# A change to a kernel

A Trainium2 kernel in raw Bass. Each change is traced through the code before it is run; then its result is given, and at the end why.

## The inputs

From the reference program:

~~~python
D_MODEL = 1024
BATCH = 1
SEQ = 1024
DEPTH = 2
DEC_BATCH = 8
DEC_SEQ = 8
PAST_LEN = 2048
PAGE_SIZE = 128
N_A_LAYERS = DEPTH // 2
N_B_LAYERS = DEPTH - N_A_LAYERS
A_HEADS = 8
A_DQK = D_MODEL // 16
A_DV = D_MODEL // A_HEADS
A_CHUNK = 64
A_F_BIAS_LO = 3.0
A_F_BIAS_HI = 6.0
B_HEADS = 8
B_D_NOPE = 128
B_D_ROPE = 64
B_D_V = 128
B_KV_RANK = D_MODEL // 4
B_Q_RANK = D_MODEL // 2
Q_BLOCK = 128
ROPE_THETA = 10000.0
ATTN_SCALE = (B_D_NOPE + B_D_ROPE) ** -0.5
N_EXPERTS = 16
N_GROUPS = 4
EXPERTS_PER_GROUP = N_EXPERTS // N_GROUPS
TOP_K = 2
D_EXPERT = D_MODEL // 2
MOE_BLOCK = 128
ALPHA = (2 * DEPTH) ** 0.25
BETA = (8 * DEPTH) ** -0.25
EPS = 1e-6
kernel_name = 'yoco_mlstm_mla_grouped_moe_decoder_step'
f32 = jnp.float32
~~~

The reference program's inputs, by name, type and shape:

~~~text
x_prompt: float32 [1, 1024, 1024]
x_sample: float32 [8, 8, 1024]
cache_latent: float32 [160, 128, 256]
cache_krope: float32 [160, 128, 64]
page_table: int32 [8, 16]
state_C: float32 [1, 8, 8, 64, 128]
state_n: float32 [1, 8, 8, 64]
state_m: float32 [1, 8, 8]
c_prompt: float32 [1, 1024]
c_sample: float32 [8, 1024]
ada_w: float32 [2, 1024, 6144]
ada_b: float32 [2, 6144]
ln_g: float32 [2, 2, 1024]
ln_b: float32 [2, 2, 1024]
a_w_in: float32 [1, 1024, 3088]
a_b_gates: float32 [1, 16]
a_norm_g: float32 [1, 1024]
a_w_out: float32 [1, 1024, 1024]
b_w_kv_a: float32 [1024, 320]
b_kv_norm_g: float32 [256]
b_w_uk: float32 [256, 8, 128]
b_w_uv: float32 [256, 8, 128]
b_w_dq: float32 [1, 1024, 512]
b_q_norm_g: float32 [1, 512]
b_w_uq: float32 [1, 512, 1536]
b_w_o: float32 [1, 1024, 1024]
router_w: float32 [1024, 16]
router_b: float32 [16]
e_w_gate: float32 [2, 16, 1024, 512]
e_w_up: float32 [2, 16, 1024, 512]
e_w_down: float32 [2, 16, 512, 1024]
~~~

## The kernel

This version passes the check below. Parts that the changes do not touch are left out, as marked.

~~~python
from contextlib import ExitStack
import math
import numpy as np
import concourse.bass as bass
from concourse import mybir
F32 = mybir.dt.float32
F32R = mybir.dt.float32r
I32 = mybir.dt.int32
ALU = mybir.AluOpType
ACT = mybir.ActivationFunctionType
AX = mybir.AxisListType.X
P = 128
D = 1024
KD = D // P
HALF = 512
SEQ = 1024
BATCHES, STEPS = 8, 8
NSAMP = BATCHES * STEPS
N = SEQ + NSAMP
PT = SEQ // P
TILES = PT + 1
# ... lines 22 to 33 left out
KVW = 2 * PAGE + PAGE + KVR
E, GROUPS, PER = 16, 4, 4
# ... lines 36 to 42 stand in the diff
SCALE = float(NOPE + ROPE) ** -0.5
NEG = -1.0e30
# ... lines 45 to 47 left out
def rows_of(t):
    return NSAMP if t is TILES - 1 else P
def load_mods(eng, g, dst, layer, which, sample, sem):
    at = (layer * 6 + which) * D
    if not sample:
        eng.dma_start(dst[:, :], g.mods[0:1, at:at + D].broadcast_to([P, D])).then_inc(sem, 16)
# ... lines 54 to 57 left out
def keep_warm(T, g, dst, n):
    for _ in range(n):
        T.matmul(dst, g.ident[:], g.ident[:], start=True, stop=True, skip_group_check=True)
def stage_front(nc, g):
    CHUNKS = A_IN // HALF
    PIECE = 4 * HALF
    RING = 3
    with nc.cleanup_on_exit(), ExitStack() as ctx:
        def sb(n, s, d=F32):
            return ctx.enter_context(nc.sbuf_tensor(f"in_{n}", s, d))
        def sem(n):
            return nc.alloc_semaphore(f"in_{n}")
# ... lines 70 to 91 left out
        psG = ctx.enter_context(nc.psum_tensor("in_psG", [P, 2, HALF], F32))
        psA = ctx.enter_context(nc.psum_tensor("in_psA", [P, HALF], F32))
        s_gw, s_gh, s_T, s_xT, s_h, s_hh, s_hl, s_hi, s_lo, s_mm, s_ev, s_gm, s_ge, s_gt, s_gc = (sem(x) for x in (
# ... lines 95 to 97 left out
        s_x = [sem(f"x_loaded{j}") for j in range(5)]
# ... lines 99 to 101 left out
        s_st = [sem("stored_even"), sem("stored_odd"), sem("stored_sample")]
# ... lines 103 to 114 left out
        at = [g.x_at + 6 * D * 4, mods_at]
# ... lines 116 to 156 left out
        def _(sp):
# ... lines 158 to 186 left out
            def spread(dst, src):
# ... lines 188 to 196 left out
            for c in range(CHUNKS):
                for t in range(TILES):
                    n, slot = rows_of(t), t % 2 if t < PT else 2
# ... lines 200 to 726 left out
def stage_mlstm(nc, g):
    ORDER = (0, PT) + tuple(range(1, PT))
    LAST = len(ORDER) - 1
    S = ORDER.index(PT)
    with nc.cleanup_on_exit(), ExitStack() as ctx:
        def sb(n, s, d=F32):
            return ctx.enter_context(nc.sbuf_tensor(f"m_{n}", s, d))
        def sem(n):
            return nc.alloc_semaphore(f"m_{n}")
# ... lines 736 to 770 left out
        psY = ctx.enter_context(nc.psum_tensor("m_psY", [P, 4, P], F32))
# ... lines 772 to 779 left out
        s_cs, s_st, s_dec = sem("state_loaded"), sem("states_stored"), sem("state_decayed")
        s_rows, s_mean, s_ss, s_dev = (sem(x) for x in ("norm_rows_loaded", "out_mean", "out_squares", "out_deviation"))
        s_kz, s_kwz = sem("batch_keys_zeroed"), sem("keys_by_batch")
        s_w = [sem(f"out_w_loaded{k}") for k in range(KD)]
        s_ng, s_side, s_hi, s_lo, s_mh, s_ml, s_out = (sem(x) for x in (
            "out_norm_loaded", "out_side_loaded", "out_w_upper", "out_w_lower", "mix_upper", "mix_lower", "tile_projected"))
# ... lines 786 to 1231 left out
        def _(v):
# ... lines 1233 to 1248 left out
            def weigh(i):
                s = i % 2
                v.wait_ge(s_sel, i + 1)
                v.wait_ge(s_S, i + 1)
                for b in range(2):
                    V.tensor_tensor(ex[:, s, b:H:2, :], ex[:, s, b:H:2, :],
                                    psT[:, b, :].rearrange("p (h s) -> p h s", h=4), ALU.mult)
                v.drain()
                v.sem_inc(s_P, 1)
# ... lines 1258 to 1355 left out
def stage_out_proj(nc, g, layer, weight, x_prompt, x_sample):
    with nc.cleanup_on_exit(), ExitStack() as ctx:
        def sb(n, s, d=F32):
            return ctx.enter_context(nc.sbuf_tensor(f"o{layer}_{n}", s, d))
        def sem(n):
            return nc.alloc_semaphore(f"o{layer}_{n}")
# ... lines 1362 to 1371 left out
        scale, shift = sb("scale", [P, D]), sb("shift", [P, D])
# ... lines 1373 to 1381 left out
        s_eps, s_ss = sem("eps_ready"), sem("squares_summed")
# ... lines 1383 to 1393 left out
        READ = 1 if EARLY else 0
# ... lines 1395 to 1398 left out
        s_hi, s_lo, s_ld, s_gate, s_rw, s_mh, s_ml, s_Y, s_read, s_mean, s_sd, s_h2, s_T, s_hT, s_R, s_done = (
# ... lines 1400 to 1404 left out
        s_sample, s_fill = sem("sample_mods_loaded"), sem("rows_filled")
        s_st = [sem("h2_stored0"), sem("h2_stored1")]
# ... lines 1407 to 1411 left out
        def _(sp):
# ... lines 1413 to 1431 left out
            sp.dma_start(rw[:, :, 0:E], g.router_w.rearrange("(k p) e -> p k e", p=P)).then_inc(s_rw, 16)
# ... lines 1433 to 1438 left out
            for which, dst in ((GATE1, gateS), (SCALE2, scaleS), (SHIFT2, shiftS)):
                load_mods(sp, g, dst, layer, which, True, s_sample)
            for t in range(TILES):
# ... lines 1442 to 1455 stand in the diff
            def project(t, ks):
# ... lines 1457 to 1523 left out
        def _(act):
# ... lines 1525 to 1530 left out
            def deviation(t):
# ... lines 1532 to 1683 left out
def stage_experts(nc, g, layer):
    with nc.cleanup_on_exit(), ExitStack() as ctx:
        def sb(n, s, d=F32):
            return ctx.enter_context(nc.sbuf_tensor(f"e{layer}_{n}", s, d))
        def sem(n):
            return nc.alloc_semaphore(f"e{layer}_{n}")
# ... lines 1690 to 1699 left out
        raw = [raw_gate_up[:, 0, :], raw_gate_up[:, 1, :], raw_down[:]]
# ... lines 1701 to 1707 stand in the diff
        psG = ctx.enter_context(nc.psum_tensor(f"e{layer}_psG", [P, 2, FE], F32))
        psH = ctx.enter_context(nc.psum_tensor(f"e{layer}_psH", [P, FT, P], F32))
        psY = ctx.enter_context(nc.psum_tensor(f"e{layer}_psY", [P, 2, HALF], F32))
# ... lines 1711 to 1714 left out
        s_tok, s_ask, s_x, s_xt, s_xh, s_xl, s_xu = (sem(n) for n in (
            "tokens_ready", "rows_asked", "rows_gathered", "rows_turned", "xT_upper", "xT_lower", "xT_half_used"))
        s_silu, s_hid, s_ht, s_hh, s_hl, s_out, s_st, s_end = (sem(n) for n in (
            "silu_ready", "hidden_ready", "hidden_turned", "hT_upper", "hT_lower", "y_out", "y_stored", "passed"))
        s_ld, s_e, s_oh, s_cnt, s_num, s_tab = (sem(x) for x in (
# ... lines 1720 to 1725 stand in the diff
        def scratch(n, shape, d=F32):
            t = nc.alloc_sbuf_tensor_at(f"e{layer}_{n}", shape, d, offset=at[0])
            at[0] += -(-math.prod(shape[1:]) * 4 // 32) * 32
            return t
        sh3 = [P, TILES, E]
        rb, counts = scratch("bias", [P, E]), scratch("counts", [P, P + TILES])
# ... lines 1732 to 1737 left out
        both, place = scratch("both", [P, TILES + 1, E], F32R), scratch("place", sh3)
        before, every = scratch("before", [P, P], F32R), scratch("every", [P, P], F32R)
        more, least = scratch("more", [P, E, TILES]), scratch("least", [P, E, TILES])
        upto, summed = scratch("upto", [P, E, E]), scratch("summed", [P, E, E])
# ... lines 1742 to 1754 stand in the diff
                                     partf[:, 1, k * TILES + lo:k * TILES + hi].unsqueeze(2).broadcast_to(shape),
                                     ALU.is_equal)
        def slots(eng, body):
            used = table(eng, g.slots_used, 0)
            with eng.Fori(0, SLOTS - 1) as b:
                with eng.If(used > b + 1):
                    body(b)
                with eng.Else():
                    eng.sem_inc(s_end, 1)
        @block.sync
        def _(sp):
# ... lines 1766 to 1768 left out
            def load(z, b):
                with sp.If(table(sp, g.slot_fresh, b) > 0):
                    e = table(sp, g.slot_expert, b) + layer * E
                    sp.wait_ge(s_lo[z], b * PIECES + PIECES)
                    fetch(z, e)
                with sp.Else():
                    sp.wait_ge(s_raw[z], b * 16)
                    sp.sem_inc(s_raw[z], 16)
                sp.drain()
# ... lines 1778 to 1785 left out
            def slot(b):
                load(DOWN, b + 1)
                load(UP, b + 2)
                load(GATE, b + 3)
# ... lines 1790 to 1803 left out
        def _(po):
# ... lines 1805 to 1821 stand in the diff
            def turn_x(b):
                pe.wait_ge(s_x, 16 * b + 16)
# ... lines 1824 to 1851 left out
            def turn_hidden(b):
                pe.wait_ge(s_hid, b + 2)
                for f in range(FT):
                    mm = T.transpose(psH[:, f, :], hid[:, f * P:(f + 1) * P], g.ident[:])
# ... lines 1856 to 1862 stand in the diff
                        mm = piece(psY[:, y2, :], hh, hl, DOWN, c, 1,
                                   lambda k: slice(k * D + y2 * HALF, k * D + (y2 + 1) * HALF))
                mm.then_inc(s_used[DOWN], 1)
            def slot(b):
                pe.wait_ge(s_xl, b * 2 + 2)
                turn_x(b + 1)
                up(b)
                pe.wait_ge(s_silu, b + 1)
                gate(b + 1, 0)
                turn_hidden(b)
                gate(b + 1, 1)
                down(b)
# ... lines 1875 to 1884 left out
            keep_warm(T, g, psG[:, 1, 0:P], 26)
            pe.wait_ge(s_slot, 1)
# ... lines 1887 to 1898 stand in the diff
            slots(pe, slot)
            last = table(pe, g.slots_used, 0) - 1
# ... lines 1901 to 1904 left out
        def _(act):
# ... lines 1906 to 1910 left out
            def renew(z, b, fresh, used, pieces=range(PIECES)):
                with act.If(fresh > 0):
                    act.wait_ge(s_used[z], used)
# ... lines 1914 to 1919 left out
            def silu(b):
                act.wait_ge(s_used[GATE], b + 1)
                S.activation(hid[:], psG[:, 0, :], ACT.Silu).then_inc(s_silu, 1)
            def copy_hidden(b):
                act.wait_ge(s_ht, b + 1)
# ... lines 1925 to 1936 stand in the diff
                if not first:
                    store(b - 1)
                act.wait_ge(s_xt, b + 2)
                act.wait_ge(s_xu, b + 1)
                copy_x(0)
                renew(DOWN, b, now, b + 1, range(2))
                act.wait_ge(s_used[UP], b + 1)
                copy_x(1)
                renew(DOWN, b, now, b + 1, range(2, PIECES))
                copy_hidden(b)
# ... lines 1947 to 1954 stand in the diff
            S.copy(before[:], g.tri[:, 2, :])
# ... lines 1956 to 1962 left out
            copy_x(1)
# ... lines 1964 to 1987 stand in the diff
            V = nc.vector
# ... lines 1989 to 2012 left out
            def slot(b):
                now, soon = (table(v, g.slot_fresh, b + j) for j in range(2))
                renew(GATE, b + 1, soon)
                lower_x(b + 1, 0)
                renew(DOWN, b, now, range(1))
                multiply(b)
                lower_x(b + 1, 1)
                renew(DOWN, b, now, range(1, 3))
                lower_hidden(b)
                renew(DOWN, b, now, range(3, PIECES))
                renew(UP, b + 1, soon)
# ... lines 2024 to 2084 left out
            def weigh():
                V.tensor_tensor(ws[:], g.weight[:, 0, :], g.weight[:, 1, :], ALU.add)
                v.drain()
                V.reciprocal(ws[:], ws[:])
# ... lines 2089 to 2094 stand in the diff
                total = psY[:, 0, TILES * E:(TILES + 1) * E]
                V.tensor_tensor(more[:], total.unsqueeze(2).broadcast_to([P, E, TILES]), least[:], ALU.is_gt)
# ... lines 2097 to 2113 left out
                places = desti[:].rearrange("p k t -> p (k t)")
# ... lines 2115 to 2120 left out
                ids = counts[:, P:P + TILES].unsqueeze(2).broadcast_to([P, TILES, SLOTS])
                V.tensor_tensor(hot_slot[:].rearrange("p k t s -> p (k t) s"),
                                counts[:, 0:SLOTS].unsqueeze(1).broadcast_to(by_slot),
# ... lines 2124 to 2130 stand in the diff
                hot_rows(V, 1, 0, 5).then_inc(s_row, 1)
                hot_rows(V, 1, 5, TILES).then_inc(s_row, 1)
            def tables():
                V.tensor_scalar(slotf[:], slotf[:], float(E - 1), None, ALU.min)
# ... lines 2135 to 2141 stand in the diff
                v.drain()
# ... lines 2143 to 2150 left out
            tables_of_counts()
# ... lines 2152 to 2157 stand in the diff
                            g.count_up[:].unsqueeze(2).broadcast_to([P, TABLE, E]), ALU.is_le)
# ... lines 2159 to 2162 left out
            lower(GATE, 0, range(3))
# ... lines 2164 to 2171 stand in the diff
            v.sem_inc(s_split, 1)
            last = table(v, g.slots_used, 0) - 1
            renew(DOWN, last, table(v, g.slot_fresh, last))
            multiply(last)
            lower_hidden(last)
def stage_combine(nc, g, layer, last):
    with nc.cleanup_on_exit(), ExitStack() as ctx:
        def sb(n, s, d=F32):
# ... lines 2180 to 2210 stand in the diff
            if last:
                for t in range(PT):
                    sp.wait_ge(s_x, t + 1)
                    sp.dma_start(g.y_prompt[t * P:(t + 1) * P, :], g.x[:, t, :]).then_inc(s_st, 16)
                sp.wait_ge(s_x, TILES)
                sp.dma_start(g.y_sample, g.x[0:NSAMP, PT, :]).then_inc(s_st, 16)
# ... lines 2217 to 2233 stand in the diff
            pe.wait_ge(s_low, 1)
            for t in range(PT):
                par = t % 2
                pe.wait_ge(s_diag, t + 1)
                pe.wait_ge(s_cen, t + 1)
                if t >= 2:
                    pe.wait_ge(s_x, t - 1)
                for a in range(2):
                    cols = slice(a * HALF, (a + 1) * HALF)
                    T.matmul(psN[:, par, cols], ones[:], both_rows[:, cols], start=True, stop=False)
                    T.matmul(psN[:, par, cols], diag[:, par, :], g.x[:, t, cols], start=False, stop=True).then_inc(s_mm, 1)
# ... lines 2245 to 2256 stand in the diff
                    act.wait_ge(s_mm, 2 * t + a + 1)
                    S.copy(g.x[:, t, cols], psN[:, t % 2, cols])
                act.drain()
                act.sem_inc(s_x, 1)
            S.activation(junk[:, 0:1], g.ones[:, 0:1], ACT.Sqrt)
# ... lines 2262 to 2269 stand in the diff
                S.activation(junk[0:n, :], zr[0:n, t % RING, :], ACT.Square, bias=nmean[0:n, par:par + 1],
                             accum_out=ssq[0:n, par:par + 1])
                act.drain()
                act.sem_inc(s_ss, 1)
# ... lines 2274 to 2281 stand in the diff
                if t >= 1:
                    out(t - 1)
        @block.vector
        def _(v):
            V = nc.vector
            V.memset(lb33[:], 0.0)
# ... lines 2288 to 2306 stand in the diff
                v.drain()
                V.scalar_tensor_tensor(out=z, in0=g.x[0:n, t, :], scalar=ALPHA, in1=z, op0=ALU.mult, op1=ALU.add,
# ... lines 2309 to 2312 left out
                v.sem_inc(s_mean, 1)
            def centred(t):
                n, par = rows_of(t), t % 2
                V.scalar_tensor_tensor(out=g.x[0:n, t, :], in0=zr[0:n, t % RING, :], scalar=nmean[0:n, par:par + 1],
                                       in1=lg[0:n, :], op0=ALU.add, op1=ALU.mult).then_inc(s_cen, 1)
            def reciprocal(t):
                n, par = rows_of(t), t % 2
                d = sd[0:n, par:par + 1]
                v.wait_ge(s_dev, t + 1)
                V.reciprocal(d, d).then_inc(s_rec, 1)
# ... lines 2323 to 2331 stand in the diff
                    gated(t + 1)
                if t == 0:
# ... lines 2334 to 2341 stand in the diff
            V.scalar_tensor_tensor(out=g.x[0:n, PT, :], in0=g.x[0:n, PT, :], scalar=sd[0:n, par:par + 1], in1=lbS[:],
                                   op0=ALU.mult, op1=ALU.add)
            v.drain()
            v.wait_ge(s_x, PT)
            v.sem_inc(s_x, 1)
def stage_combine_latents(nc, g):
# ... lines 2348 to 2350 left out
    with nc.cleanup_on_exit(), ExitStack() as ctx:
        def sb(n, s, d=F32):
            return ctx.enter_context(nc.sbuf_tensor(f"l_{n}", s, d))
        def sem(n):
            return nc.alloc_semaphore(f"l_{n}")
# ... lines 2356 to 2371 left out
        scale, shift = sb("scale", [P, D]), sb("shift", [P, D])
# ... lines 2373 to 2388 left out
        s_vT, s_vec, s_up, s_low, s_braw, s_bup, s_blow = (sem(x) for x in (
# ... lines 2390 to 2408 stand in the diff
            load_mods(sp, g, gateS, 0, GATE2, True, s_gateS)
            load_mods(sp, g, scale, 1, SCALE1, True, s_mods)
            sp.dma_start(lg[0:NSAMP, :], g.ln_g[1:2, :].broadcast_to([NSAMP, D])).then_inc(s_ln, 16)
            sp.dma_start(lb[0:NSAMP, :], g.ln_b[1:2, :].broadcast_to([NSAMP, D])).then_inc(s_ln, 16)
            def keep(i):
                t, n = i, rows_of(i)
                sp.wait_ge(s_zn, i + 1)
                sp.dma_start(g.x_kept[t * P:t * P + n, :], g.x[0:n, t, :]).then_inc(s_kept[i % 2], 16)
            def store(i):
                t, n, par = i, rows_of(i), i % 2
                sp.wait_ge(s_nrm, i + 1)
                sp.dma_start(g.lat[t * P:t * P + n, :], lat[0:n, par, :]).then_inc(s_st[par], 16)
                sp.dma_start(g.krope[t * P:t * P + n, :], kr[0:n, par, 0, :]).then_inc(s_st[par], 16)
            for i in range(TILES):
# ... lines 2423 to 2431 left out
                if i >= 2:
                    sp.wait_ge(s_T, 2 * (i - 1))
                    sp.wait_ge(s_kept[i % 2], 16 * (i // 2))
                    sp.dma_start(g.x[:, i - 2, :], g.w_uq[i - 2:i - 1].rearrange("o p n -> (o p) n")
                                 ).then_inc(g.s_first[i - 2], 16)
            store(LAST)
            keep(LAST)
            sp.wait_ge(s_st[0], 32 * (PT // 2 + 1))
            sp.wait_ge(s_st[1], 32 * (PT // 2))
            sp.wait_ge(s_kept[0], 16 * (PT // 2 + 1))
# ... lines 2442 to 2459 stand in the diff
            pe.wait_ge(g.s_l_rows, 64)
# ... lines 2461 to 2467 left out
            def turn(i, z):
                t, n = i, rows_of(i)
                pe.wait_ge(s_zn, i + 1)
# ... lines 2471 to 2533 left out
            mm.then_inc(s_mm, 1)
# ... lines 2535 to 2537 left out
        def _(act):
# ... lines 2539 to 2541 left out
            def upper(k):
                act.wait_ge(s_vec, 1)
                act.wait_ge(g.s_l_raw, 32)
                S.activation(whk[:, k, :], raw[:, k, 0:KVA], ACT.Copy, scale=feat[:, 0, k:k + 1])
# ... lines 2546 to 2556 stand in the diff
                S.activation(sd[0:n, par:par + 1], sd[0:n, par:par + 1], ACT.Sqrt).then_inc(s_dev, 1)
            def normalise_x(i):
                t, n, par = i, rows_of(i), i % 2
                act.wait_ge(s_off, i + 1)
                z = g.x[0:n, t, :]
                S.activation(z, z, ACT.Identity, bias=off[0:n, par:par + 1], scale=sd[0:n, par:par + 1]
                             ).then_inc(s_zn, 1)
# ... lines 2564 to 2579 left out
            def back(i):
# ... lines 2581 to 2587 left out
                act.drain()
# ... lines 2589 to 2598 stand in the diff
            normalise_x(0)
            copy_turned(0, 0)
# ... lines 2601 to 2607 stand in the diff
            act.drain()
            act.sem_inc(s_bup, 1)
            deviation(1)
            normalise_x(1)
            for i in range(TILES):
                if i == PT:
                    act.wait_ge(s_hT, 1)
# ... lines 2615 to 2622 stand in the diff
                    back(i - 1)
                if i + 2 < TILES:
                    deviation(i + 2)
# ... lines 2626 to 2632 left out
        def _(v):
# ... lines 2634 to 2649 left out
            def lower(k):
# ... lines 2651 to 2656 left out
                v.drain()
# ... lines 2658 to 2668 stand in the diff
                    v.wait_ge(g.s_l_gate, 16)
                V.tensor_tensor(z, z, (gateS if t == PT else gate)[0:n, :], ALU.mult).then_inc(s_gated, 1)
                v.drain()
# ... lines 2672 to 2678 stand in the diff
                    V.bn_stats(stats[0:n, a, :], z[:, a * HALF:(a + 1) * HALF])
# ... lines 2680 to 2682 left out
                V.tensor_scalar(sd[0:n, par:par + 1], mv[0:n, par, 1:2], EPS, None, ALU.add).then_inc(s_var, 1)
            def offset(i):
                n, par = rows_of(i), i % 2
                d = sd[0:n, par:par + 1]
                v.wait_ge(s_dev, i + 1)
# ... lines 2688 to 2782 left out
def stage_attend(nc, g):
# ... lines 2784 to 2787 left out
    with nc.cleanup_on_exit(), ExitStack() as ctx:
        def sb(n, s, d=F32):
            return ctx.enter_context(nc.sbuf_tensor(f"a_{n}", s, d))
        def sem(n):
            return nc.alloc_semaphore(f"a_{n}")
# ... lines 2793 to 3144 left out
        def _(act):
# ... lines 3146 to 3182 left out
            def head(pair, par2, more=True):
                h = pair * 2 + par2
                kind = list(tiles(par2))
                def exp(t, i, c):
                    par, (at, parts) = t % 2, banks(par2, t)
                    act.wait_ge(s_max, h * TILE_COUNT + t + 1)
                    if i is None:
                        if c >= 1:
                            S.activation(alpha[:, c % 2:c % 2 + 1], dS[:], ACT.Exp)
                        S.activation(pb[:, par, 0:HALF], psS[:, at, :], ACT.Exp, bias=nm[:, par:par + 1],
                                     scale=SCALE, accum_out=rsum[:, par:par + 1])
# ... lines 3194 to 3461 left out
def constants():
# ... lines 3463 to 3484 left out
    o["trig_feat"] = np.concatenate([cos, cos, -sin, sin], 1)[SEQ:].T
# ... lines 3486 to 3491 stand in the diff
CONST_SHAPES = {k: (v.shape, v.dtype) for k, v in constants().items()}
RESIDENT = ("ident", "tri", "lmask", "qmask", "smask", "zmask", "count_down", "count_up", "steps")
def build(nc, ins, const, outs, stages=99):
    g = Shared()
    g.x_prompt = ins["x_prompt"]
# ... lines 3497 to 3533 left out
    g.const = const
    ctx = ExitStack()
    with ctx:
        def dram(n, s, d=F32):
            return nc.dram_tensor(n, s, d, kind="Internal").ap()
        def sb(n, s, d=F32):
            return ctx.enter_context(nc.sbuf_tensor(n, s, d))
        g.mods = dram("mods", [9, 12 * D])
        g.qkvo = dram("qkvo", [N, A_IN])
# ... lines 3543 to 3549 stand in the diff
        g.x = sb("x", [P, TILES, D])
# ... lines 3551 to 3562 left out
        g.count_up = g.resident["count_up"]
# ... lines 3564 to 3570 stand in the diff
        with ExitStack() as gated:
            def gsb(n, s):
                return gated.enter_context(nc.sbuf_tensor(n, s, F32))
# ... lines 3574 to 3588 left out
            with nc.sbuf_tensor("mixT0", [P, KD, N], F32) as g.mixT, nc.psum_tensor("o0_ps", [P, 2, D], F32) as g.o_ps:
# ... lines 3590 to 3609 left out
        with nc.sbuf_tensor("mixT1", [P, KD, N], F32) as g.mixT:
            with ExitStack() as attending:
                def asb(n, s):
                    return attending.enter_context(nc.sbuf_tensor(n, s, F32))
# ... lines 3614 to 3617 left out
                g.s_first = [attending.enter_context(nc.semaphore(f"first_weights{h}")) for h in range(H)]
# ... lines 3619 to 3631 left out
def kernel(**inputs):
# ... lines 3633 to 3638 left out
    table = constants()
    const = {k: nc.dram_tensor(f"const_{k}", v.shape, mybir.dt.from_np(v.dtype), kind="ExternalInput").ap()
# ... lines 3641 to 3657 left out
~~~

## The check

Each version is built for the chip and then run in the instruction-level simulator with its race detector on. The run must end, and the outputs must be finite and agree with the reference within bounds. A version can fail by a data race, a semaphore race, a deadlock, NaN or inf, wrong values, a read of memory that it has not written, or a refusal by the build. The simulator fills memory that was never written with NaN and refuses most reads of bytes that still belong to an earlier tile. The race detector takes semaphore waits and drains, with what follows from them, as order. Queue order serves between TensorE's matmuls and transposes, except in the row-tile case below; on another engine it does not order a compute instruction's write after an earlier compute instruction's read, whatever the distance. It also counts as data races, when nothing orders them, two engines on one PSUM bank and 32-partition quadrant, reads included; two matmuls from different row tiles of one tiling mode into one bank and quadrant; and two Pool instructions in which different Q7 cores both read or both write the same 16 partitions, the cores being counted from each operand's start partition. A wait on an engine's compute instruction covers its earlier compute instructions. Most reads of SBUF or PSUM bytes last written under another tensor's name are refused, padding included.

## Change 1, to the kernel above

~~~diff
--- before.py
+++ after.py
@@ -36,7 +36,6 @@
 FE = 512
 FT = FE // P
 SLOTS = (2 * N + E * (P - 1)) // P
-FULL = 2 * N // P
 TABLE = SLOTS + 3
 ALPHA = 4.0 ** 0.25
 EPS = 1e-6
@@ -1442,14 +1441,13 @@
                 n = rows_of(t)
                 sp.wait_ge(s_h2, t + 1)
                 sp.dma_start(g.h2[t * P:t * P + n, :], h2[0:n, t % 2, :]).then_inc(s_st[t % 2], 16)
-                first = FULL + 2 * t
-                if layer == 0 and first < SLOTS:
-                    more = min(2, SLOTS - first) * P
-                    sp.dma_start(g.yrows[first * P:first * P + more, :], g.x_prompt[0:more, :]).then_inc(s_fill, 16)
+                if layer == 0:
+                    for j in range(2):
+                        sp.dma_start(g.ysum[j][t * P:(t + 1) * P, :], g.const["zeros"]).then_inc(s_fill, 16)
             sp.wait_ge(s_st[0], 16 * (PT // 2 + 1))
             sp.wait_ge(s_st[1], 16 * (PT // 2))
             if layer == 0:
-                sp.wait_ge(s_fill, 16 * -(-(SLOTS - FULL) // 2))
+                sp.wait_ge(s_fill, 16 * 2 * TILES)
         @block.tensor
         def _(pe):
             T = nc.tensor
@@ -1701,7 +1699,8 @@
         wh = sb("wh", [P, 3, UNIT], F32R)
         routing_at = nc.sbuf_base + UNIT * 4
         wl = sb("wl", [P, 3, UNIT], F32R)
-        tokens, tok = sb("tokens", [P, SLOTS], I32), sb("tok", [P, 1], I32)
+        tokens, tok = sb("tokens", [P, SLOTS], I32), sb("tok", [P, 2], I32)
+        row_weight, places = sb("row_weight", [P, SLOTS]), sb("places", [P, SLOTS], I32)
         xg = sb("xg", [P, D])
         y = sb("y", [P, D])
         psX = ctx.enter_context(nc.psum_tensor(f"e{layer}_psX", [P, KD, P], F32))
@@ -1720,6 +1719,8 @@
             "side_loaded", "exp_ready", "choices", "counted", "tokens_summed", "tables_ready"))
         s_low_tri, s_slot, s_row = (sem(x) for x in ("triangle_ready", "slots_ready", "rows_ready"))
         s_split = sem("weights_all_split")
+        s_norm, s_hw, s_wsum, s_rw, s_added, s_last = (sem(x) for x in (
+            "weights_of_choices", "marks_weighted", "row_weights_summed", "row_weights_ready", "rows_added", "last_rows_added"))
         block = ctx.enter_context(nc.Block())
         GATE, UP, DOWN = range(3)
         at = [routing_at]
@@ -1742,13 +1743,15 @@
         blocks, ends, tmp = scratch("blocks", [P, E]), scratch("ends", [P, E]), scratch("start", [P, E])
         destf, desti = scratch("dest_float", [P, 2, TILES]), scratch("dest_whole", [P, 2, TILES], I32)
         parti, partf = scratch("part_whole", [P, 2, 2 * TILES], I32), scratch("part_float", [P, 2, 2 * TILES])
-        hot_slot, hot_row = scratch("hot_slot", [P, 2, TILES, SLOTS], F32R), scratch("hot_row", [P, 2, TILES, P], F32R)
+        hot_slot, hot_row = scratch("hot_slot", [P, 2, TILES, SLOTS]), scratch("hot_row", [P, 2, TILES, P], F32R)
+        hot_id, hot_weight = scratch("hot_id", [P, 2, TILES, SLOTS], F32R), scratch("hot_weight", [P, 2, TILES, SLOTS])
+        row_at, spread = scratch("row_at", [P, 1]), scratch("spread", [P, SLOTS])
         full = scratch("full", [P, TABLE, E])
         slotf, fresh, taken = (scratch(n, [P, TABLE]) for n in ("slot_float", "fresh", "taken"))
         assert at[0] <= routing_at + 2 * UNIT * 4
         def table(eng, t, at):
             most = E - 1 if t is g.slot_expert else SLOTS
-            return eng.value_load(t[0:1, bass.ds(at, 1)], min_val=1 if t is g.slots_used else 0, max_val=most)
+            return eng.value_load(t[0:1, bass.ds(at, 1)], min_val=2 * N // P if t is g.slots_used else 0, max_val=most)
         def hot_rows(v, k, lo, hi):
             shape = [P, hi - lo, P]
             return v.tensor_tensor(hot_row[:, k, lo:hi, :], counts[:, 0:P].unsqueeze(1).broadcast_to(shape),
@@ -1805,17 +1808,42 @@
             def gather(rows):
                 nc.gpsimd.indirect_dma_start(xg[:], None, g.h2, bass.IndirectOffsetOnAxis(rows, axis=0)
                                              ).then_inc(s_x, 16)
+            def add_rows(b, landed, count):
+                nc.gpsimd.tensor_copy(tok[:, 1:2], places[:, bass.ds(b, 1)])
+                po.drain()
+                po.wait_ge(s_out, b + 4)
+                po.sem_inc(s_ask, 1)
+                nc.gpsimd.indirect_dma_start(g.ysum[layer], bass.IndirectOffsetOnAxis(tok[:, 1:2], axis=0), y[:], None,
+                                             compute_op=ALU.add).then_inc(landed, 16)
+                po.wait_ge(landed, count)
+                po.sem_inc(s_added, 1)
             po.wait_ge(s_tok, 1)
             gather(tokens[:, 0:1])
+            po.wait_ge(s_norm, 1)
+            nc.gpsimd.tensor_tensor(hot_weight[:].rearrange("p k t s -> p (k t) s"),
+                                    hot_slot[:].rearrange("p k t s -> p (k t) s"),
+                                    g.weight[:].rearrange("p k t -> p (k t)").unsqueeze(2).broadcast_to([P, 2 * TILES, SLOTS]),
+                                    ALU.mult).then_inc(s_hw, 1)
             po.wait_ge(s_tab, 1)
             def slot(b):
                 po.wait_ge(s_x, 16 * b + 16)
-                nc.gpsimd.tensor_copy(tok[:], tokens[:, bass.ds(b + 1, 1)])
+                nc.gpsimd.tensor_copy(tok[:, 0:1], tokens[:, bass.ds(b + 1, 1)])
                 po.drain()
                 po.wait_ge(s_xt, b + 1)
                 po.sem_inc(s_ask, 1)
-                gather(tok[:])
-            slots(po, slot)
+                gather(tok[:, 0:1])
+            po.wait_ge(s_rw, 1)
+            used = table(po, g.slots_used, 0)
+            slot(0)
+            slot(1)
+            with po.Fori(0, SLOTS - 3) as b:
+                with po.If(used > b + 3):
+                    slot(b + 2)
+                    add_rows(b, s_st, 16 * b + 16)
+                with po.Else():
+                    po.sem_inc(s_end, 1)
+            for j in (3, 2, 1):
+                add_rows(used - j, s_last, 64 - 16 * j)
         @block.tensor
         def _(pe):
             T = nc.tensor
@@ -1856,7 +1884,7 @@
                 mm.then_inc(s_ht, 1)
             def down(b):
                 pe.wait_ge(s_hl, b + 1)
-                pe.wait_ge(s_out, b + 1)
+                pe.wait_ge(s_out, b + 3)
                 for c in range(PIECES):
                     pe.wait_ge(s_lo[DOWN], b * PIECES + PIECES + c + 1)
                     for y2 in range(2):
@@ -1887,12 +1915,18 @@
             for j, (k, lo, hi) in enumerate(((0, 0, TILES), (1, 0, 5), (1, 5, TILES))):
                 pe.wait_ge(s_row, j + 1)
                 for t in range(lo, hi):
-                    mm = T.matmul(psH[:, 0, 0:SLOTS], hot_row[:, k, t, :], hot_slot[:, k, t, :],
+                    mm = T.matmul(psH[:, 0, 0:SLOTS], hot_row[:, k, t, :], hot_id[:, k, t, :],
                                   start=(k == 0 and t == 0), stop=(k == 1 and t == TILES - 1))
             mm.then_inc(s_num, 1)
             keep_warm(T, g, psG[:, 1, 0:P], 11)
             turn_x(0)
-            keep_warm(T, g, psG[:, 1, 0:P], 3)
+            pe.wait_ge(s_hw, 1)
+            pe.wait_ge(s_tok, 1)
+            for k in range(2):
+                for t in range(TILES):
+                    mm = T.matmul(psH[:, 1, 0:SLOTS], hot_row[:, k, t, :].bitcast(F32), hot_weight[:, k, t, :],
+                                  start=(k == 0 and t == 0), stop=(k == 1 and t == TILES - 1))
+            mm.then_inc(s_wsum, 1)
             gate(0, 0)
             gate(0, 1)
             pe.wait_ge(s_tab, 1)
@@ -1925,12 +1959,11 @@
                 S.copy(hh[:], psH[:]).then_inc(s_hh, 1)
             def store(b):
                 act.wait_ge(s_used[DOWN], b + 2)
-                act.wait_ge(s_st, 16 * b + 32)
+                act.wait_ge(s_added, b + 2)
                 for z in range(2):
-                    S.copy(y[:, z * HALF:(z + 1) * HALF], psY[:, z, :])
+                    S.activation(y[:, z * HALF:(z + 1) * HALF], psY[:, z, :], ACT.Copy, scale=row_weight[:, bass.ds(b, 1)])
                 act.drain()
                 act.sem_inc(s_out, 1)
-                act.dma_start(g.yrows[bass.ds(b * P, P), :], y[:]).then_inc(s_st, 16)
             def slot(b, first=False):
                 now, soon = (table(act, g.slot_fresh, b + j) for j in range(2))
                 renew(GATE, b + 1, soon, b + 1)
@@ -1947,8 +1980,8 @@
                 renew(UP, b + 1, soon, b + 1, range(2))
                 silu(b + 1)
                 renew(UP, b + 1, soon, b + 1, range(2, PIECES))
-            act.sem_inc(s_st, 32)
-            act.sem_inc(s_out, 1)
+            act.sem_inc(s_added, 2)
+            act.sem_inc(s_out, 3)
             for z in range(3):
                 act.sem_inc(s_hi[z], PIECES)
             S.activation(sc[:], g.logits[:], ACT.Exp, scale=-1.0).then_inc(s_e, 1)
@@ -1964,24 +1997,19 @@
             silu(0)
             act.wait_ge(s_tab, 1)
             used = table(act, g.slots_used, 0)
-            with act.If(used > 1):
-                slot(0, True)
-            with act.Else():
-                act.sem_inc(s_end, 1)
+            act.wait_ge(s_rw, 1)
+            slot(0, True)
             with act.Fori(1, SLOTS - 1) as b:
                 with act.If(used > b + 1):
                     slot(b)
                 with act.Else():
                     act.sem_inc(s_end, 1)
             last = used - 1
-            with act.If(used > 1):
-                store(act.value_load(g.slots_used[0:1, 0:1], min_val=2, max_val=SLOTS) - 2)
-            with act.Else():
-                act.sem_inc(s_end, 1)
+            store(used - 2)
             renew(DOWN, last, table(act, g.slot_fresh, last), last + 1)
             copy_hidden(last)
             store(last)
-            act.wait_ge(s_st, used * 16 + 32)
+            act.wait_ge(s_added, used + 2)
             act.sem_inc(s_end, 1)
         @block.vector
         def _(v):
@@ -2089,6 +2117,9 @@
                 v.drain()
                 for k in range(2):
                     V.tensor_tensor(g.weight[:, k, :], g.weight[:, k, :], ws[:], ALU.mult)
+                V.tensor_scalar(row_at[:], counts[:, P:P + 1], float(N), None, ALU.add)
+                v.drain()
+                V.memset(g.weight[NSAMP:P, :, TILES - 1:TILES], 0.0).then_inc(s_norm, 1)
             def count():
                 v.wait_ge(s_cnt, 1)
                 counted = psY[:, 0, 0:TILES * E].rearrange("p (t e) -> p t e", e=E)
@@ -2124,7 +2155,7 @@
                                 partf[:, 0, :].unsqueeze(2).broadcast_to(by_slot), ALU.is_equal)
                 v.drain()
                 for k in range(2):
-                    V.tensor_tensor(hot_slot[:, k, :, :], hot_slot[:, k, :, :].bitcast(F32), ids, ALU.mult)
+                    V.tensor_tensor(hot_id[:, k, :, :], hot_slot[:, k, :, :], ids, ALU.mult)
                 v.drain()
                 v.sem_inc(s_slot, 1)
                 hot_rows(V, 0, 0, TILES).then_inc(s_row, 1)
@@ -2135,7 +2166,6 @@
                 V.memset(fresh[:, 0:1], 1.0)
                 V.tensor_tensor(taken[:], ends[:, E - 1:E].broadcast_to([P, TABLE]), g.count_up[:], ALU.is_gt)
                 V.tensor_copy(g.slots_used[:], ends[:, E - 1:E])
-                V.tensor_copy(g.dest[:], destf[:])
                 v.drain()
                 V.tensor_copy(g.slot_expert[:], slotf[:])
                 V.tensor_tensor(fresh[:, 1:], slotf[:, 1:], slotf[:, 0:TABLE - 1], ALU.is_gt)
@@ -2152,6 +2182,7 @@
             choose()
             marked_sums(sc, g.weight[:])
             count()
+            weigh()
             v.wait_ge(s_num, 1)
             V.tensor_scalar(tokens[:], psH[:, 0, 0:SLOTS], float(N), None, ALU.add).then_inc(s_tok, 1)
             V.tensor_tensor(full[:], ends[:].unsqueeze(1).broadcast_to([P, TABLE, E]),
@@ -2164,8 +2195,12 @@
             lower_x(0, 0)
             lower_x(0, 1)
             lower(GATE, 0, range(3, PIECES))
-            weigh()
+            v.wait_ge(s_wsum, 1)
+            V.tensor_copy(row_weight[:], psH[:, 1, 0:SLOTS])
+            V.tensor_scalar(spread[:], psH[:, 0, 0:SLOTS], 0.0, row_at[:], ALU.is_ge, ALU.mult)
             v.drain()
+            V.scalar_tensor_tensor(out=places[:], in0=psH[:, 0, 0:SLOTS], scalar=float(N), in1=spread[:],
+                                   op0=ALU.add, op1=ALU.add).then_inc(s_rw, 1)
             lower(UP, 0)
             slots(v, slot)
             v.drain()
@@ -2180,31 +2215,37 @@
             return ctx.enter_context(nc.sbuf_tensor(f"c{layer}_{n}", s, d))
         def sem(n):
             return nc.alloc_semaphore(f"c{layer}_{n}")
-        RING = 4
+        RING = 6
         zr, junk = sb("z", [P, RING, D]), sb("squares", [P, D])
         total, nmean, ssq, sd = (sb(n, [P, 2]) for n in ("total", "minus_mean", "sum_squares", "sd"))
         eps, diag = sb("eps", [P, 1]), sb("diagonal", [P, 2, P])
         lg, lbS, gate = sb("lg", [P, D]), sb("lb_sample", [NSAMP, D]), sb("gate", [P, 2, D])
         lb33, both_rows, ones = sb("lb33", [P, D]), sb("lb_rows", [P, D], F32R), sb("ones_copy", [P, P], F32R)
-        ya, yb = sb("ya", [P, RING, D]), sb("yb", [P, RING, D])
         psN = ctx.enter_context(nc.psum_tensor(f"c{layer}_psN", [P, 2, D], F32))
         s_zero, s_lb, s_lg, s_lbS, s_gate, s_gateS, s_row, s_low = (sem(x) for x in (
             "rows_zeroed", "lb_loaded", "lg_loaded", "lb_sample_loaded", "gate_loaded", "gate_sample_loaded",
             "lb_upper", "lb_lower"))
-        s_first, s_both, s_mean, s_ss, s_dev, s_cen, s_rec, s_diag, s_mm, s_x, s_st = (sem(x) for x in (
-            "first_weighted", "both_summed", "mean_ready", "squares_summed", "deviation", "centred", "reciprocal",
+        s_mean, s_ss, s_dev, s_cen, s_rec, s_diag, s_mm, s_x, s_st = (sem(x) for x in (
+            "mean_ready", "squares_summed", "deviation", "centred", "reciprocal",
             "diagonal_ready", "scaled", "x_ready", "y_stored"))
-        s_g = [sem(f"rows_gathered{r}") for r in range(RING)]
+        s_g = [sem(f"rows_loaded{t}") for t in range(TILES)]
         block = ctx.enter_context(nc.Block())
+        def load(eng, t):
+            n, r = rows_of(t), t % RING
+            eng.dma_start(zr[0:n, r, :], g.ysum[layer][t * P:t * P + n, :]).then_inc(s_g[t], 16)
         @block.sync
         def _(sp):
             r = 2 * layer + 1
+            load(sp, 0)
+            load(sp, 1)
             load_mods(sp, g, gate[:, 0, :], layer, GATE2, False, s_gate)
             sp.wait_ge(s_zero, 1)
             sp.dma_start(lb33[0:1, :], g.ln_b[r:r + 1, :]).then_inc(s_lb, 16)
             sp.dma_start(lb33[32:33, :], g.ln_b[r:r + 1, :]).then_inc(s_lb, 16)
-            sp.wait_ge(s_g[0], 32)
+            sp.wait_ge(s_g[0], 16)
             sp.dma_start(lg[:], g.ln_g[r:r + 1, :].broadcast_to([P, D])).then_inc(s_lg, 16)
+            for t in range(2, RING):
+                load(sp, t)
             sp.wait_ge(s_cen, 1)
             load_mods(sp, g, gate[:, 1, :], layer, GATE2, True, s_gateS)
             sp.dma_start(lbS[:], g.ln_b[r:r + 1, :].broadcast_to([NSAMP, D])).then_inc(s_lbS, 16)
@@ -2217,17 +2258,10 @@
                 sp.wait_ge(s_st, 16 * TILES)
         @block.gpsimd
         def _(po):
-            def gather(t):
-                n, r = rows_of(t), t % RING
-                for k, y in enumerate((ya, yb)):
-                    nc.gpsimd.indirect_dma_start(y[0:n, r, :], None, g.yrows,
-                                                 bass.IndirectOffsetOnAxis(g.dest[0:n, k, t:t + 1], axis=0)
-                                                 ).then_inc(s_g[r], 16)
-            for t in range(RING):
-                gather(t)
             for t in range(RING, TILES):
-                po.wait_ge(s_both, t - RING + 1)
-                gather(t)
+                po.wait_ge(s_cen, t - RING + 1)
+                po.wait_ge(s_ss, t - RING + 1)
+                load(po, t)
         @block.tensor
         def _(pe):
             T = nc.tensor
@@ -2245,12 +2279,6 @@
         @block.scalar
         def _(act):
             S = nc.scalar
-            def first(t):
-                n, r = rows_of(t), t % RING
-                act.wait_ge(s_g[r], 32 * (t // RING) + 32)
-                if t >= RING:
-                    act.wait_ge(s_cen, t - RING + 1)
-                S.activation(zr[0:n, r, :], ya[0:n, r, :], ACT.Copy, scale=g.weight[0:n, 0, t:t + 1]).then_inc(s_first, 1)
             def out(t):
                 for a in range(2):
                     cols = slice(a * HALF, (a + 1) * HALF)
@@ -2262,8 +2290,6 @@
             S.copy(ones[:], g.ones[:])
             act.wait_ge(s_lb, 32)
             S.copy(both_rows[:], lb33[:]).then_inc(s_row, 1)
-            for t in range(3):
-                first(t)
             for t in range(TILES):
                 n, par = rows_of(t), t % 2
                 act.wait_ge(s_mean, t + 1)
@@ -2274,8 +2300,6 @@
                 act.wait_ge(s_ss, t + 1)
                 S.activation(sd[0:n, par:par + 1], ssq[0:n, par:par + 1], ACT.Sqrt, bias=eps[0:n, :], scale=1.0 / D
                              ).then_inc(s_dev, 1)
-                if t + 3 < TILES:
-                    first(t + 3)
                 if t < PT:
                     act.wait_ge(s_rec, t + 1)
                     S.activation(diag[:, par, :], g.ident[:], ACT.Copy, scale=sd[:, par:par + 1]).then_inc(s_diag, 1)
@@ -2288,19 +2312,13 @@
             V.memset(eps[:], EPS)
             v.drain()
             v.sem_inc(s_zero, 1)
-            def both(t):
-                n, r = rows_of(t), t % RING
-                z = zr[0:n, r, :]
-                v.wait_ge(s_first, t + 1)
-                V.scalar_tensor_tensor(out=z, in0=yb[0:n, r, :], scalar=g.weight[0:n, 1, t:t + 1], in1=z,
-                                       op0=ALU.mult, op1=ALU.add).then_inc(s_both, 1)
             def gated(t):
                 n, z = rows_of(t), zr[0:rows_of(t), t % RING, :]
                 if t == PT:
                     v.wait_ge(s_gateS, 16 * BATCHES)
                 else:
                     v.wait_ge(s_gate, 16)
-                v.drain()
+                v.wait_ge(s_g[t], 16)
                 V.tensor_tensor(z, z, gate[0:n, t // PT, :], ALU.mult)
             def residual(t):
                 n, par, z = rows_of(t), t % 2, zr[0:rows_of(t), t % RING, :]
@@ -2323,9 +2341,7 @@
             v.wait_ge(s_row, 1)
             V.tensor_tensor(both_rows[32:33, :], lb33[32:33, :], both_rows[32:33, :].bitcast(F32), ALU.subtract
                             ).then_inc(s_low, 1)
-            both(0)
             gated(0)
-            both(1)
             for t in range(TILES):
                 residual(t)
                 if t + 1 < TILES:
@@ -2334,8 +2350,6 @@
                     v.wait_ge(s_lg, 16)
                 centred(t)
                 reciprocal(t)
-                if t + 2 < TILES:
-                    both(t + 2)
             v.wait_ge(s_lbS, 16)
             v.drain()
             n, par = NSAMP, PT % 2
@@ -2390,19 +2404,25 @@
             "rows_turned", "features_ready", "w_upper", "w_lower", "raw_in_bias", "bias_upper", "bias_lower"))
         s_gateS, s_ln, s_mods, s_side, s_wdq = (sem(x) for x in (
             "gate_sample_loaded", "norm_loaded", "mods_loaded", "side_loaded", "wdq_loaded"))
-        s_first, s_gated, s_mid, s_var, s_dev, s_off, s_zn, s_h = (sem(x) for x in (
-            "first_weighted", "gated", "y_used", "variance", "deviation", "offset_ready", "normalised_x",
+        s_gated, s_mid, s_var, s_dev, s_off, s_zn, s_h = (sem(x) for x in (
+            "gated", "y_used", "variance", "deviation", "offset_ready", "normalised_x",
             "h_ready"))
-        s_g = [sem("rows_gathered0"), sem("rows_gathered1")]
+        s_g = [sem(f"rows_loaded{i}") for i in range(TILES)]
         s_T, s_xh, s_xl, s_mm, s_ss, s_ms, s_root, s_nrm, s_post, s_out, s_cql, s_hT, s_hTc = (sem(x) for x in (
             "turned", "x_upper", "x_lower", "projected", "squares_summed", "mean_squares", "roots", "normalised",
             "latents_turned", "latents_out", "cq_lower", "h_turned", "h_copied"))
         s_st = [sem("rows_stored0"), sem("rows_stored1")]
         s_kept = [sem("x_kept0"), sem("x_kept1")]
         block = ctx.enter_context(nc.Block())
+        def rows_y(i):
+            return y[0:rows_of(i), i // 2 % 2, i % 2, :]
+        def load(eng, i):
+            eng.dma_start(rows_y(i), g.ysum[0][i * P:i * P + rows_of(i), :]).then_inc(s_g[i], 16)
         @block.sync
         def _(sp):
-            sp.wait_ge(s_g[0], 32)
+            for i in range(4):
+                load(sp, i)
+            sp.wait_ge(s_g[0], 16)
             sp.dma_start(gkv[:], g.kv_norm_g.broadcast_to([P, KVR])).then_inc(s_side, 16)
             sp.dma_start(gq[:], g.q_norm_g.broadcast_to([P, QR])).then_inc(s_side, 16)
             sp.dma_start(trig[:], g.const["trig_tok"]).then_inc(s_side, 16)
@@ -2442,18 +2462,9 @@
             sp.wait_ge(s_kept[1], 16 * (PT // 2))
         @block.gpsimd
         def _(po):
-            def gather(i):
-                t, n = i, rows_of(i)
-                for k in range(2):
-                    nc.gpsimd.indirect_dma_start(y[0:n, i % 2, k, :], None, g.yrows,
-                                                 bass.IndirectOffsetOnAxis(g.dest[0:n, k, t:t + 1], axis=0)
-                                                 ).then_inc(s_g[i % 2], 16)
-            gather(0)
-            po.wait_ge(s_g[0], 32)
-            gather(1)
-            for i in range(2, TILES):
-                po.wait_ge(s_mid, i - 1)
-                gather(i)
+            for i in range(4, TILES):
+                po.wait_ge(s_mid, i - 3)
+                load(po, i)
         @block.tensor
         def _(pe):
             T = nc.tensor
@@ -2546,11 +2557,6 @@
                 S.activation(whq[:, k, :], raw[:, k, KVA:], ACT.Copy, scale=gain[:, k:k + 1])
                 act.drain()
                 act.sem_inc(s_up, 1)
-            def first(i):
-                t, n = i, rows_of(i)
-                act.wait_ge(s_g[i % 2], 32 * (i // 2) + 32)
-                S.activation(y[0:n, i % 2, 0, :], y[0:n, i % 2, 0, :], ACT.Copy,
-                             scale=g.weight[0:n, 0, t:t + 1]).then_inc(s_first, 1)
             def deviation(i):
                 n, par = rows_of(i), i % 2
                 act.wait_ge(s_var, i + 1)
@@ -2589,10 +2595,8 @@
                 act.sem_inc(s_out, 1)
             for k in range(3):
                 upper(k)
-            first(0)
             for k in range(3, 5):
                 upper(k)
-            first(1)
             for k in range(5, 6):
                 upper(k)
             deviation(0)
@@ -2601,7 +2605,6 @@
             copy_turned(0, 1)
             for k in range(6, KD):
                 upper(k)
-            first(2)
             act.wait_ge(s_braw, KD)
             S.copy(both_rows[:, 0:KVA], flatL[0:33, 0:KVA])
             S.copy(both_rows[:, KVA:], flatC[0:33, :])
@@ -2615,8 +2618,6 @@
                     S.copy(hT, psQ[:, i % 2, :].rearrange("p (k t) -> p k t", k=KD)).then_inc(s_hTc, 1)
                 if i >= 1:
                     squares(i - 1)
-                if i + 3 < TILES:
-                    first(i + 3)
                 if i + 1 < TILES:
                     copy_turned(i + 1, 0)
                 if i >= 1:
@@ -2658,11 +2659,8 @@
                 v.sem_inc(s_low, 1)
             def gated(i):
                 t, n = i, rows_of(i)
-                z = y[0:n, i % 2, 0, :]
-                v.wait_ge(s_first, i + 1)
-                V.scalar_tensor_tensor(out=z, in0=y[0:n, i % 2, 1, :], scalar=g.weight[0:n, 1, t:t + 1], in1=z,
-                                       op0=ALU.mult, op1=ALU.add)
-                v.drain()
+                z = rows_y(i)
+                v.wait_ge(s_g[i], 16)
                 if t == PT:
                     v.wait_ge(s_gateS, 16 * BATCHES)
                 else:
@@ -2672,7 +2670,7 @@
             def middle(i):
                 t, n, par = i, rows_of(i), i % 2
                 z = g.x[0:n, t, :]
-                V.scalar_tensor_tensor(out=z, in0=z, scalar=ALPHA, in1=y[0:n, par, 0, :], op0=ALU.mult, op1=ALU.add)
+                V.scalar_tensor_tensor(out=z, in0=z, scalar=ALPHA, in1=rows_y(i), op0=ALU.mult, op1=ALU.add)
                 v.drain()
                 v.sem_inc(s_mid, 1)
                 for a in range(2):
@@ -3486,6 +3484,7 @@
     o["trig_cos"] = np.concatenate([cos] * 4, 1)[:SEQ].T
     o["trig_sin"] = np.concatenate([sin, -sin] * 2, 1)[:SEQ].T
     o = {k: np.ascontiguousarray(v, dtype=np.float32) for k, v in o.items()}
+    o["zeros"] = np.zeros((P, D), np.float32)
     ids = np.arange(TILES * P).reshape(TILES, P).T - N
     o["counts"] = np.concatenate([np.broadcast_to(np.arange(P)[None], (P, P)), ids], 1).astype(np.float32)
     return o
@@ -3543,7 +3542,7 @@
         g.MD = dram("M_by_chunk", [TILES, H, P])
         g.interD = dram("inter_by_chunk", [TILES, H, P])
         g.h2 = dram("h2", [N + 1, D])
-        g.yrows = dram("yrows", [SLOTS * P, D])
+        g.ysum = [dram(f"y_summed{j}", [(TILES + 1) * P, D]) for j in range(2)]
         g.x_kept = dram("x_kept", [N, D])
         g.x_done = dram("x_done", [N, D])
         g.x_at = -(-nc.sbuf_base // 32) * 32
@@ -3564,7 +3563,6 @@
         g.steps = g.resident["steps"]
         g.logits = sb("logits", [P, TILES, E])
         g.weight = sb("weight", [P, 2, TILES])
-        g.dest = sb("dest", [P, 2, TILES], I32)
         g.slot_expert = sb("slot_expert", [P, TABLE], I32)
         g.slot_fresh = sb("slot_fresh", [P, TABLE], I32)
         g.slots_used = sb("slots_used", [P, 1], I32)
~~~

### Trace

1. Hunks in order.
- `FULL` goes; `yrows` becomes two DRAM tensors `g.ysum[j]` of `(TILES + 1) * P` rows. `stage_out_proj` layer 0 writes zeros into them on `s_fill`.
- `stage_experts`: `tok` gets two columns, `row_weight`, `places`, six semaphores; scratch gains `hot_id`, `hot_weight`, `row_at`, `spread`.
- Pool: `add_rows`, an accumulating scatter on `s_st`/`s_last`; a multiply into `hot_weight`; a loop of its own.
- PE: a second sum into `psH[:, 1, 0:SLOTS]`; `down` waits on `s_out` 3.
- Act: `store` scales by `row_weight` and waits on `s_added`.
- DVE: `weigh` earlier; `places` computed.
- `stage_combine` and `stage_combine_latents`: plain loads of `ysum`, rings of 6 and 4, one semaphore per tile.
- Constants gain `zeros`; `g.dest` goes.

2. Constants: N = 1024 + 64 = 1088, TILES = 9, SLOTS = (2176 + 2032) // 128 = 32. `2 * N // P` = 17, so `used` lies in 17 to 32. `used - 3` is at least 14, and the removal of the `used > 1` branches is sound.

3. Does the Pool loop cover every slot? `slot(0)`, `slot(1)`, then for `used > b + 3` it runs `slot(b + 2)` and `add_rows(b)`. At used = 17, b ends at 13: gathers reach `slot(15)`, which fetches row block 16, and adds reach 13. The tail `for j in (3, 2, 1)` adds 14, 15, 16. The `s_last` counts `64 - 16 * j` are 16, 32, 48. At used = 32, b ends at 28, within `Fori(0, SLOTS - 3)`. All slots are covered once.

4. Output handshake. Act starts `s_out` at 3 and `s_added` at 2. `store(0)` waits for `s_added` 2, met, and raises `s_out` to 4; `add_rows(0)` waits for `s_out` b + 4 = 4. `store(1)` waits for 3, reached after the landed wait of `add_rows(0)`. `down(0)` needs 3, met at the start; `down(1)` needs 4, after `store(0)` has read `psY`. At the end `used + 2` is exactly two plus all adds. `y` is therefore not rewritten under its DMA.

5. Can Pool and Act wait on each other? `add_rows(b)` needs `store(b)`, which Act runs in its slot b + 1 before it waits for `s_xt`. The gather that PE needs for block b + 3 is issued in `slot(b + 2)`, ahead of `add_rows(b)`. `slot(b + 2)` needs `s_xt` b + 3, that is `turn_x(b + 2)` in PE slot b + 1, ahead of that slot's `down`. No cycle appears in the printed lines.

6. `tok` reuse: column 0 is rewritten after `s_x` has landed, column 1 after `po.wait_ge(landed, count)`. Successive accumulates into `ysum` are separated by the same wait, which is what the Trainium skill's DMA page asks for accumulating DMAs that touch the same bytes. They are issued from Pool, where accumulate is allowed.

7. The new PE sum. `psH` is one bank. The group's first matmul clears that bank's bits, not its data, so `psH[:, 0]` keeps its sum, as the PSUM page states. DVE reads `psH[:, 0]` for `tokens` and signals `s_tok`; PE waits for `s_tok` before writing `psH[:, 1]`, and DVE waits for `s_wsum` before its next reads. `turn_hidden(0)` overwrites `psH` after DVE's later `multiply(0)`. The bank is ordered on both sides.

8. `hot_weight`: `s_norm` comes after `count()` in DVE order, so `hot_slot` and `g.weight` are final, with the dead sample rows zeroed by the memset at partition 64. PE waits for `s_hw`. Both operands of the new matmul are fp32. The scratch shares bytes with `wl` UP and DOWN. DVE's first lower pass of UP, `lower(UP, 0)`, follows `v.wait_ge(s_wsum, 1)`, so it is ordered after this read. DVE's DOWN pass comes later still, in `slots(v, slot)`, after all scratch reads listed.

9. Combine. A load into ring slot t - 6 waits for `s_cen` and `s_ss` at t - 5; for t = 6 that is 1, the completion of tile 0's two readers. Tiles 0 to 5 go into untouched slots. `gated(t)` waits for `s_g[t]` 16 and `residual` drains before using `z`. In the latents stage, load i = 4 waits for `s_mid` 1, raised after the drain that follows the read of `rows_y(0)`; i = 8 waits for 5. `rows_y(4)` is `y[:, 0, 0]`, the same place as i = 0. Both rings hold.

10. Which rows does the scatter touch? `ids` is t * 128 + p - 1088, negative for a real token. A filled row of `psH[:, 0]` gives `places` = token. An empty row holds 0, so `spread` is `row_at` = p and `places` = 1088 + p. These indices are distinct within one DMA and stay at or below 1215, inside the 1280 allocated rows. Bounds and uniqueness close.

11. Who wrote those rows first? The fill runs `for t in range(TILES)` over `g.ysum[j][t * P:(t + 1) * P, :]`: t = 0 gives rows 0 to 127, t = 4 gives 512 to 639, t = 8 gives 1024 to 1151. Rows 1152 to 1279 of each tensor get no zeros, and no printed line writes them otherwise. Padding with p at least 64 goes to 1152 through 1215.

12. Is such padding met? Each expert's assignments are padded to whole blocks of 128, with rows filled from partition 0. Unless all sixteen counts are multiples of 128, some block ends short, and partition 127 of it targets row 1215. The skill's DMA page says that an accumulating DMA reads its destination and writes it later. `compute_op=ALU.add` thus reads DRAM never written, starting in layer 0. The addend there is finite with weight 0, but 0 plus the NaN fill stays NaN. Neither combine stage reads past row 1087, so outputs would not show it; the fault is the read itself.

13. The removed fill supports this concern: the earlier code filled `yrows` from slot FULL to SLOTS, although the gathers name only rows that were stored. Unwritten rows of an indirectly addressed tensor were evidently kept from existing there.

14. Weighing. Handshakes, rings and the PSUM bank close. The certain defect is the accumulate onto unfilled rows 1152 to 1215 in `add_rows`, on any schedule with a padded block. The forecast is a refused read of never-written memory, with NaN on the way as the neighbouring label; a pass remains possible if the accumulate's destination read goes unchecked.

Verdict before the run: it reads memory that it has not written, or goes out of bounds (chance of passing: 27 in 100).

### Result

The version passed the check. It also gave the right result on a Trainium2 chip.

## Why change 1 passed

A near version failed with a data race:

~~~text
RaceCondition: Single-core race (core 0)
WRITE(c1_z) without proper synchronization with prior op READ(c1_z) which is Activation instruction #1677, but this WRITE is only synchronized with Activation instructions through #1676. The current op is SDMA packets on SWDGE queue 0 (qPoolDynamic) engines 0,1,2,3,4,5,6,7,8,9,10,11,12,13,14,15 (#188 on engine 0).
Prior Instruction I-16648 : ACT Activation wait:S[c1_mean_ready]>=1 out=[dt.float32@c1_squares_set:[[1024, 128], [1, 1024]], dt.float32@c1_sum_squares_set:[[2, 128], [1, 1]]] in=[dt.float32@c1_z_set:[[6144, 128], [1, 1024]], dt.float32@c1_minus_mean_set:[[2, 128], [1, 1]], 1, 0] func=ActivationFunctionType.Square 
[cut]
~~~

From that version to this one:

~~~diff
--- before.py
+++ after.py
@@ -2261,4 +2261,5 @@
             for t in range(RING, TILES):
                 po.wait_ge(s_cen, t - RING + 1)
+                po.wait_ge(s_ss, t - RING + 1)
                 load(po, t)
         @block.tensor
~~~

The place that could most easily have broken is the six-slot `zr` ring in `stage_combine`. `load(po, t)` overwrites the slot of tile t - 6, and two engines read that slot: DVE in `centred`, and ScalarE in the `ACT.Square` activation. Both read after `s_mean`, and `centred(t)` does not wait for the Square, so `po.wait_ge(s_cen, t - RING + 1)` covers only the DVE read. The added `po.wait_ge(s_ss, t - RING + 1)` covers the other: `s_ss` rises after the Square and `act.drain()`. For t = 6 both waits ask for 1.

The near version lacks that line. Its message names this pair: a write of `c1_z` by SDMA packets on `qPoolDynamic`, and the read by Activation instruction #1677, `func=ActivationFunctionType.Square`, waiting for `c1_mean_ready` >= 1, which is tile 0. The write was ordered only through #1676. The code and the message decide the case: a reload must be ordered after every reader of the slot.

Rows 1152 to 1215 of `ysum` are not filled, yet by the printed arithmetic padding can add into them. Both combine stages read at most row 1087, so their contents reach no output. This version passed and was right on the chip.

The trace in hindsight. Step 12 went wrong. It found that padded rows `1088 + p` can exceed the filled 1152 rows, which the printed arithmetic supports, and then assumed that the accumulate's destination read of unwritten DRAM must be refused. Its own last sentence held the answer to the effect: neither combine stage reads past row 1087, so those rows cannot reach an output. Why the run did not refuse the destination read is not shown by any message; likely the checker does not treat it as a refused read.

Step 13 was weak support: an earlier fill of `yrows` for indirect gathers does not prove a rule about an accumulating scatter. Step 14 carried the error of step 12 on: it called the accumulate onto rows 1152 to 1215 a certain defect, and the run did not fail on it.

Step 9 did reach the decisive place and closed it rightly with `s_cen` and `s_ss`, but said only "two readers" and did not name the Square or show that `s_cen` alone leaves it open.

To carry over. When a ring slot is refilled directly by a DMA in place of a gather into separate buffers, list every engine that reads the slot and check that the reload is ordered after each, since one engine's semaphore need not cover another's read.
